# A change to a kernel

A Trainium2 kernel in Tile. Each change is traced through the code before it is run; then its result is given, and at the end why.

## The inputs

From the reference program:

~~~python
D_MODEL = 1024
BATCH = 1
SEQ = 256
DEPTH = 1
CHUNK = 64
D_MIX = D_MODEL
C_CONV = D_MIX // 4
CONV_WIDTH = 31
N_HEADS = 8
HEAD_DIM = 64
D_ATT = N_HEADS * HEAD_DIM
D_Q_LAT = 256
D_KV_LAT = 128
IDX_HEADS = 8
IDX_DIM = 64
TOPK_MAX = 256
Q_BLOCK = 128
C_POOL = D_MIX // 4
POOL_WINDOWS = (2, 4, 8, 16)
POOL_GROUP = C_POOL // 4
N_GROUPS = 4
EXPERTS_PER_GROUP = 8
N_EXPERTS = N_GROUPS * EXPERTS_PER_GROUP
D_EXPERT = 512
MOE_BLOCK = 128
EPS = 1e-6
IN_SPLITS = (C_CONV, C_CONV, D_Q_LAT, D_KV_LAT, IDX_HEADS * IDX_DIM, IDX_DIM, IDX_HEADS, C_POOL)
N_IN = sum(IN_SPLITS)
D_MIX_2 = D_MODEL
GDN_HEADS = 4
GDN_HEAD_DIM = 128
GDN_WIDTH = GDN_HEADS * GDN_HEAD_DIM
SC_WIDTH = D_MIX_2 - GDN_WIDTH
SC_GROUPS = 8
GDN_CONV = 4
SC_CONV = 3
D_FF = -(-8 * D_MODEL // (3 * 256)) * 256
RMS_EPS = 1e-6
L2_EPS = 1e-6
Q_OFF = 0
K_OFF = GDN_WIDTH
V_OFF = 2 * GDN_WIDTH
Z_OFF = 3 * GDN_WIDTH
A_OFF = 4 * GDN_WIDTH
BETA_OFF = A_OFF + GDN_HEADS
SCB_OFF = BETA_OFF + GDN_HEADS
def setup_inputs(seed=0):
    out = dict(first_inputs(seed))
    for name, value in second_inputs(seed + 1).items():
        if name != "x":
            out[name + "_2"] = value
    return out
def setup_inputs(seed=0):
    import zlib
    import numpy as np
    out = dict(_drawn_inputs(seed))
    spreads = {}
    factors = {'norm1_g': 3.602,
     'conv_b': 8.0,
     'conv_ln_g': 7.347,
     'conv_ln_b': 28.91,
     'q_norm_g': 8.0,
     'kv_norm_g': 5.277,
     'pool_scale': 3.126,
     'router_g_b': 64.0,
     'router_e_b': 38.137,
     'norm1_w_2': 5.738,
     'A_log_2': 2.834,
     'gdn_norm_w_2': 194.545,
     'norm2_w_2': 46.238,
     'norm_f_w_2': 7.767,
     'norm2_g': 4.396,
     'dt_bias_2': 3.642}
    for name, (base, spread) in spreads.items():
        noise = np.random.default_rng([zlib.crc32(name.encode()), seed]).standard_normal(out[name].shape)
        drawn = base * np.exp(spread * noise) if base else spread * noise
        out[name] = __import__('jax').numpy.asarray(drawn.astype(out[name].dtype))
    for name, factor in factors.items():
        out[name] = (out[name] * factor).astype(out[name].dtype)
    return out
~~~

## The kernel

This version passes the check below. Parts that the changes do not touch are left out, as marked.

~~~python
from contextlib import ExitStack
import numpy as np
import concourse.bass as bass
import concourse.tile as tile
from concourse import mybir
F32 = mybir.dt.float32
F32R = mybir.dt.float32r
BF = mybir.dt.bfloat16
I32 = mybir.dt.int32
U32 = mybir.dt.uint32
AF = mybir.ActivationFunctionType
OP = mybir.AluOpType
AX = mybir.AxisListType
PSUM = bass.MemoryType.PSUM
D = 1024
EPS = 1e-6
NEG = -1.0e38
GONE = -3.0e38
# ... lines 19 to 25 left out
PCOLS = [("c", 8), ("c2", 8), ("n1g", 8), ("n2g", 8), ("n1w2", 8), ("n2w2", 8), ("fg", 8), ("nf", 8),
         ("mb0", 16), ("mb1", 16), ("mb2", 16), ("ab0", 16), ("ab1", 16), ("ab2", 16), ("pk", 24),
         ("convk", 62), ("convb", 2), ("lng", 2), ("lnb", 2), ("qng", 2), ("kvg", 1),
         ("pscale", 2), ("router", 8 * 36), ("ab", 64), ("cqkv", 48), ("csh", 12)]
BCOLS = [("rbias", 36), ("alog", 4), ("dtb", 4), ("gnw", 128)]
KCOLS = [("ident", 128), ("tri", 128), ("io64", 64), ("io32", 32)]
GCOLS = [("btri", 128), ("bone", 128), ("half", 256), ("ist", 64), ("mk", 64), ("mkT", 64),
         ("m1", 64), ("m1T", 64), ("mT", 5 * 64)]
POFF, NP = _offsets(PCOLS)
BOFF, NB = _offsets(BCOLS)
KOFF, NK = _offsets(KCOLS)
GOFF, NG = _offsets(GCOLS)
def build(tc, A, dbg=None):
    nc = tc.nc
    ctx = ExitStack()
    dbg = dbg or {}
    def tap(name, ap):
        if name in dbg:
            nc.sync.dma_start(dbg[name], ap)
    con = ctx.enter_context(tc.tile_pool(name="con", bufs=1))
    ring = ctx.enter_context(tc.tile_pool(name="ring", bufs=4))
    res = ctx.enter_context(tc.tile_pool(name="res", bufs=1))
    early = ExitStack()
    ring2 = early.enter_context(tc.tile_pool(name="ring2", bufs=3))
    loads, tiles, index = [], {}, {}
    def want(name, shape, parts):
        index[name] = len(loads)
        loads.append((name, shape, parts))
    mw = A["mod_w"].rearrange("(p k) n -> p k n", k=8)
    aw = A["w_ada_2"].rearrange("(p k) n -> p k n", k=8)
    wi = A["w_in"].rearrange("(k p) n -> p k n", p=128)
    wo = A["w_out"].rearrange("(c p) n -> p c n", p=128)
    def mod_loads(name, w, c0):
# ... lines 59 to 76 stand in the diff
        w3e = A["exp_w3"][e].rearrange("(p k) f -> p k f", k=8)
        for k in range(0, 8, 4):
            want(f"w13_{e}_{k}", [128, 2, 4, 512],
                 [((slice(None), 0), w1e[:, k:k + 4]), ((slice(None), 1), w3e[:, k:k + 4])])
        want(f"w2_{e}", [128, 2, 2048],
             [(None, A["exp_w2"][e].rearrange("(h p c) n -> p h (c n)", h=2, c=2))])
    w2i = A["w_in_2"].rearrange("(k p) n -> p k n", p=128)
    BASE2 = dict(k=512, q=0, v=1024, z=1536, c=2568, h=3080, b=2056)
    def in2(n):
        want("w2i_" + n, [128, 8, 512], [(None, w2i[:, :, BASE2[n]:BASE2[n] + 512])])
    def ad(g, k):
        c0 = 2048 * g
        want(f"ada{g}_{k}", [128, 2, 2048], [(None, aw[:, k:k + 2, c0:c0 + 2048])])
    in2("k")
    in2("q")
    in2("v")
    ad(1, 0)
    in2("z")
    ad(1, 2)
    in2("c")
    ad(1, 4)
    in2("h")
    ad(1, 6)
    in2("b")
    for k in range(0, 8, 2):
        ad(2, k)
    wo2 = A["w_out_2"].rearrange("(c p) n -> p c n", p=128)
    for c in (4, 0):
        want(f"wo2_{c}", [128, 4, 1024], [(None, wo2[:, c:c + 4])])
# ... lines 106 to 108 left out
    for f in range(0, 2816, 512):
        n = min(512, 2816 - f)
        want(f"wg_{f}", [128, 8, n], [(None, wga[:, :, f:f + n])])
        want(f"wu_{f}", [128, 8, n], [(None, wup[:, :, f:f + n])])
        want(f"wd_{f}", [128, n // 128, 1024], [(None, wdn[:, f // 128:(f + n) // 128])])
    RING = 7
    nload = [0]
    def pump(upto):
        while nload[0] < min(upto, len(loads)):
# ... lines 118 to 121 left out
            t = rp.tile([128, 4096], F32, name="ring")
# ... lines 123 to 127 left out
            for sub, src in parts:
                dst = v if sub is None else v[sub]
                if len(src.shape) == 3 and len(dst.shape) == 2:
                    dst = dst.rearrange("p (a b) -> p a b", a=src.shape[1])
                nc.sync.dma_start(dst, src)
            tiles[name] = v
            nload[0] += 1
    def get(name):
        pump(index[name] + 1)
        return tiles[name]
# ... lines 138 to 140 left out
    ones = con.tile([128, 32], F32, name="ones")
    nc.gpsimd.memset(ones, 1.0)
    mhalf = con.tile([128, 8], F32, name="mhalf")
    nc.gpsimd.memset(mhalf, -0.5)
    def P(name, i=None, n=1):
        o, w = POFF[name]
        return par[:, o:o + w] if i is None else par[:, o + i:o + i + n]
# ... lines 148 to 153 left out
    ident = K("ident")
    x1T = res.tile([128, 8, 256], F32, name="x1T")
    fs = ExitStack()
    fr = fs.enter_context(tc.tile_pool(name="fr", bufs=1))
    fps = fs.enter_context(tc.tile_pool(name="fps", bufs=1, space=PSUM))
    def bank():
        return fps.tile([128, 512], F32, name="bank", bufs=6)
    def side():
        return fps.tile([128, 512], F32, name="side", bufs=1)
    def f4(name):
        return fr.tile([128, 1024], F32, name=name, tag="f4", bufs=6)
    X = [f4("X") for _ in range(2)]
# ... lines 166 to 170 left out
    nc.scalar.dma_start(brow, A["brow"].to_broadcast([128, NB]))
# ... lines 172 to 174 left out
    nc.vector.tensor_copy(cr, cs[:, :, :, None].to_broadcast([128, 2, 8, 32]))
    def mod_rows(name, which):
        ps = fps.tile([128, 512], F32, name="mod")
        for k in range(8):
            w = get(f"{name}_{k // 2 * 2}")
            for j in range(4):
                nc.tensor.matmul(ps[32 * j:32 * j + 32, :], cr[:, which, k, :], w[:, k % 2, 512 * j:512 * j + 512],
                                 start=(k == 0), stop=(k == 7))
        R = fr.tile([128, 512], F32, name="modR")
        nc.vector.tensor_copy(R, ps)
        return R
    def rsqrt(r, ss, scale):
        nc.vector.tensor_scalar(r, ss, scale, EPS, op0=OP.mult, op1=OP.add)
        nc.gpsimd.tensor_tensor(r, r, mhalf[:, :r.shape[1]], op=OP.pow)
    def row_cols(pool, bk, R):
        pt = bk()
        for b in range(4):
            nc.tensor.transpose(pt[:, 128 * b:128 * b + 128], R[:, 128 * b:128 * b + 128], ident)
        return pt
    def half_cols(pt, h):
        return pt.rearrange("p (b h j x) -> p h j b x", b=4, h=2, j=2)[:, h, :, :, 0]
    def c8(ap):
        return ap.rearrange("p (j b) -> p j b", j=2)
    def acc_start(halves_, name, which):
        for k in range(8):
            w = get(f"{name}_{k // 2 * 2}")
            sc = cs[:, which, k:k + 1]
            for s in range(2):
                r = slice(1024 * s, 1024 * s + 1024)
                acc = halves_[s]
                if k == 0:
                    nc.vector.tensor_scalar(acc, w[:, 0, r], sc, None, op0=OP.mult)
                else:
                    nc.vector.scalar_tensor_tensor(acc, w[:, k % 2, r], sc, acc, op0=OP.mult, op1=OP.add)
        return halves_
    def acc_cols(pool, bk, acc, pk=None):
        ps = bk()
        for j in range(4):
            if pk is None:
                src = acc[j // 2][:, 512 * (j % 2):512 * (j % 2) + 512]
            else:
                src = acc[pk].rearrange("q (p k) -> q k p", k=8)
                src = src[:, 4 * (j % 2):4 * (j % 2) + 4, :]
            nc.tensor.matmul(ps[32 * j:32 * j + 32, :], ones, src, start=True, stop=True)
        R = pool.tile([128, 512], F32, name="modR")
        nc.scalar.activation(R, ps, AF.Copy)
        return row_cols(pool, bk, R)
    def col_sums(pool, bk, items, nq):
        ps = bk()
        left, seen = {}, set()
        for q, _, _ in items:
            left[q] = left.get(q, 0) + 1
# ... lines 227 to 233 left out
        pt = ps[:, 256:512]
        for a in range(2):
            nc.tensor.transpose(pt[:, n * a:n * a + n], sr[:n, 128 * a:128 * a + 128], ident[:n, :n])
        return pt[:, :2 * n].rearrange("p (a q x) -> p a q x", a=2, q=nq)[:, :, :, 0]
    def tok_row(dst, col):
        for a in range(2):
            nc.tensor.transpose(dst[:, 128 * a:128 * a + 128], col[:, a:a + 1].to_broadcast([128, 128]), ident)
    def tools(pool):
        def split(src, a, b):
            v = []
            for n in ("wH", "wL"):
                w = pool.tile([128, 528], F32R, name=n, bufs=3)[:, :a * b]
                v.append(w.rearrange("p (a b) -> p a b", a=a) if a > 1 else w)
            d = [x.rearrange("p a (r c) -> p a r c", c=src.shape[-1]) if len(src.shape) == 4 else x for x in v]
            nc.scalar.activation(d[0], src, AF.Copy)
            nc.vector.tensor_sub(d[1], src, d[0])
            return v
        def prodT(ps, w, c0, h):
            if c0 is not None:
                w = w[:, :, c0:c0 + 128]
            for q in range(0, 8, 4):
                wH, wL = split(w[:, q:q + 4], 4, 128)
                for k in range(4):
                    nc.tensor.matmul(ps, wH[:, k], h[0][:, q + k], start=(q + k == 0), stop=False)
                    nc.tensor.matmul(ps, wL[:, k], h[0][:, q + k], start=False, stop=False)
                for k in range(4):
                    nc.tensor.matmul(ps, wH[:, k], h[1][:, q + k], start=False, stop=(q + k == 7))
        def down(pss, w, h, first, last):
            for k in range(8):
                if k % 4 == 0:
                    wH, wL = split(w[:, 128 * k:128 * k + 512], 1, 512)
                c = slice(128 * (k % 4), 128 * (k % 4) + 128)
                for i, (lw, rh) in enumerate(((wH, h[0]), (wH, h[1]), (wL, h[0]))):
                    nc.tensor.matmul(pss[k // 2][:, 256 * (k % 2):256 * (k % 2) + 256], lw[:, c], rh,
                                     start=first and i == 0 and k % 2 == 0, stop=last and i == 2,
                                     skip_group_check=True)
        return split, prodT, down
    ss1 = fr.tile([128, 2], F32, name="ss1")
    r1 = fr.tile([128, 2], F32, name="r1")
    xh = [f4("xh") for _ in range(2)]
    for a in range(2):
        nc.scalar.activation(xh[a], X[a], AF.Square, accum_out=ss1[:, a:a + 1])
    rsqrt(r1, ss1, 1.0 / D)
    for a in range(2):
        nc.vector.tensor_scalar(xh[a], X[a], r1[:, a:a + 1], None, op0=OP.mult)
    def transposed(src, kk, ps):
        for j in range(2):
            for a in range(2):
                c = 128 * (2 * kk + j)
                nc.tensor.transpose(ps[:, 256 * j + 128 * a:256 * j + 128 * a + 128], src[a][:, c:c + 128], ident)
        return ps
    R0 = mod_rows("mod0", 0)
    for kk in range(4):
        nc.scalar.activation(x1T[:, 2 * kk:2 * kk + 2], transposed(X, kk, bank()), AF.Copy)
    hps = [transposed(xh, kk, bank()) for kk in range(4)]
    pt = row_cols(fr, bank, R0)
    G1 = fr.tile([128, 8], F32, name="G1")
    S1 = fr.tile([128, 8], F32, name="S1")
    nc.vector.tensor_add(c8(G1), half_cols(pt, 1), c8(P("mb0", 8, 8)))
# ... lines 293 to 394 stand in the diff
                for j in range(2):
                    nc.tensor.matmul(ps[64 * j:64 * j + 64, a:a + 1], s[:, 128 * a + 64 * j:128 * a + 64 * j + 64],
                                     ones[:, 0:1], start=(n == 0 and a == 0), stop=(n == len(sqs) - 1),
                                     skip_group_check=True)
    def chan_rsqrt(sqs, scale):
        ps = bank()
        tok_sums(ps, sqs)
        r = fr.tile([128, 2], F32, name="cr_r", bufs=2)
        rsqrt(r, ps[:, 0:2], scale)
        tok_row(ps[:, 256:512], r)
        rb = fr.tile([128, 256], F32, name="rb", tag="q1", bufs=4)
        nc.scalar.activation(rb, ps[:, 256:512], AF.Copy)
        return rb
    def sq1(src):
        s = fr.tile([128, 256], F32, name="sq", tag="q1", bufs=4)
        nc.scalar.activation(s, src, AF.Square)
        return s
    psq = bank()
    for j in range(2):
        zT(psq[:, 256 * j:256 * j + 256], wc, 128 * j)
    rbq = chan_rsqrt([sq1(psq[:, 256 * j:256 * j + 256]) for j in range(2)], 1.0 / 256.0)
    for j in range(2):
        nc.vector.scalar_tensor_tensor(cqT[:, j], psq[:, 256 * j:256 * j + 256], P("qng", j), rbq,
                                       op0=OP.mult, op1=OP.mult)
    psk = bank()
# ... lines 420 to 425 stand in the diff
        for j in range(2):
            for i in range(2):
                nc.tensor.matmul(ps[:, 256 * j:256 * j + 256], wuq[:, i, 128 * (c + j):128 * (c + j) + 128],
                                 cqT[:, i], start=(i == 0), stop=(i == 1))
        nc.scalar.activation(qT[:, c:c + 2], ps, AF.Copy)
    kvt = fr.tile([128, 288], F32, name="kvt", tag="k2")[:, :256].rearrange("p (a c) -> p a c", a=2)
    ps = bank()
# ... lines 433 to 438 stand in the diff
        for i in range(2):
            for s in range(2):
                r = slice(64 * s, 64 * s + 64)
                nc.tensor.matmul(pss[s][:, 256 * i:256 * i + 256], wuk[r, c + i, :], qT[r, c + i, :],
                                 start=True, stop=True)
# ... lines 444 to 463 stand in the diff
        for a in (1, 0):
            S = 128 + 128 * a
            Lg[a] = f4("Lg").rearrange("p (h t) -> p h t", h=4)
            for h in range(0, 4, 2):
                ps = bank()
                for j in range(2):
                    nc.tensor.matmul(ps[:, 256 * j:256 * j + S], qaT[hh][:, h + j, 128 * a:128 * a + 128],
# ... lines 471 to 477 stand in the diff
                    nc.scalar.activation(Lg[a][:, j, :S], Lg[a][:, j, :S], AF.Exp, bias=nmx[:, a, j:j + 1],
                                         scale=0.125, accum_out=sm[:, a, j:j + 1])
                nc.vector.reciprocal(sm[:, a, h:h + 2], sm[:, a, h:h + 2])
                for j in range(h, h + 2):
                    nc.vector.tensor_scalar(Lg[a][:, j, :S], Lg[a][:, j, :S], sm[:, a, j:j + 1], None, op0=OP.mult)
        ctxT = f4("ctxT").rearrange("p (h t) -> p h t", h=4)
        for a in (1, 0):
            pc = bank()
            for b in range(a + 1):
                pp = bank()
                for j in range(4):
                    nc.tensor.transpose(pp[:, 128 * j:128 * j + 128], Lg[a][:, j, 128 * b:128 * b + 128], ident)
                pT = fr.tile([128, 512], F32, name="pT", tag="r2", bufs=3)
                if b:
                    nc.vector.tensor_copy(pT, pp)
                else:
                    nc.scalar.activation(pT, pp, AF.Copy)
                nc.tensor.matmul(pc, kvt[:, b], pT, start=(b == 0), stop=(b == a))
            nc.scalar.activation(ctxT[:, :, 128 * a:128 * a + 128], pc.rearrange("p (a b) -> p a b", a=4), AF.Copy)
        ps = bank()
        for j in range(2):
            for s in range(2):
                h = 2 * j + s
                nc.tensor.matmul(ps[64 * s:64 * s + 64, 256 * j:256 * j + 256],
# ... lines 502 to 525 stand in the diff
        else:
            nc.vector.scalar_tensor_tensor(V[:, 0], U[:, 0, t:t + 256], kc[0][t], V[:, 0], op0=OP.mult, op1=OP.add)
    psm = side()
    for j in range(2):
        for q in range(4):
            nc.tensor.matmul(psm[32 * q:32 * q + 32, :256], ones, V[:, j], start=(j == 0), stop=(j == 1))
    mean = fr.tile([128, 256], F32, name="mean", tag="q1", bufs=4)
    nc.scalar.activation(mean, psm[:, :256], AF.Copy, scale=1.0 / 256.0)
    for j in range(2):
        nc.vector.tensor_sub(V[:, j], V[:, j], mean)
    rbv = chan_rsqrt([sq1(V[:, j]) for j in range(2)], 1.0 / 256.0)
    for j in range(2):
        nc.vector.tensor_mul(V[:, j], V[:, j], rbv)
# ... lines 539 to 562 stand in the diff
    nc.vector.scalar_tensor_tensor(G2, G2, 1.0, P("n2g"), op0=OP.add, op1=OP.mult)
    nc.vector.tensor_add(c8(g2), half_cols(pt, 1), c8(P("mb2", 8, 8)))
    nc.vector.tensor_add(G2p, perm_cols(R, 0), P("pk", 8, 8))
    nc.vector.scalar_tensor_tensor(G2p, G2p, 1.0, P("pk", 16, 8), op0=OP.add, op1=OP.mult)
    rw = P("router").rearrange("p (k n) -> p k n", k=8)
    rwG = fr.tile([128, 8, 36], F32, name="rwG", tag="k2")
    nc.vector.tensor_mul(rwG, rw, G2[:, :, None].to_broadcast([128, 8, 36]))
    psb = side()
    for k in range(8):
        nc.tensor.matmul(psb[:, 0:36], S2[:, k:k + 1].to_broadcast([128, 128]), rw[:, k],
                         start=(k == 0), stop=(k == 7))
    rb2 = fr.tile([128, 36], F32, name="rb2")
    nc.vector.tensor_add(rb2, psb[:, 0:36], B("rbias"))
    w0, w1 = get("wout0"), get("wout1")
    po = [bank() for _ in range(4)]
    for n, c in enumerate((6, 7, 0, 1, 2, 3, 4, 5)):
        down(po, (w0 if c < 4 else w1)[:, c % 4], (mixT[0][:, c], mixT[1][:, c]), n == 0, n == 7)
    psl = bank()
    pst = bank()
    for k in range(8):
        nc.vector.scalar_tensor_tensor(x1T[:, k], po[k // 2][:, 256 * (k % 2):256 * (k % 2) + 256], g1[:, k:k + 1],
                                       x1T[:, k], op0=OP.mult, op1=OP.add)
    tap("x1T", x1T)
    tok_sums(pst, [sq1(x1T[:, k]) for k in range(8)])
    r2 = res.tile([128, 2], F32, name="r2")
    rsqrt(r2, pst[:, 0:2], 1.0 / D)
    for k in range(8):
        nc.tensor.matmul(psl[:36, :256], rwG[:, k], x1T[:, k], start=(k == 0), stop=(k == 7))
    lgT = fr.tile([128, 256], F32, name="lgT", tag="q1", bufs=4)[:36]
    nc.vector.tensor_copy(lgT, psl[:36, :256])
    L = res.tile([128, 2, 36], F32, name="L")
    for a in range(2):
        nc.tensor.transpose(psl[:, 256 + 36 * a:292 + 36 * a], lgT[:, 128 * a:128 * a + 128], ident[:36, :36])
        nc.vector.scalar_tensor_tensor(L[:, a], psl[:, 256 + 36 * a:292 + 36 * a], r2[:, a:a + 1], rb2,
                                       op0=OP.mult, op1=OP.add)
    R = mod_rows("ada0", 1)
    pt = row_cols(fr, side, R)
    nc.vector.tensor_add(c8(S3), half_cols(pt, 0), c8(P("ab0", 0, 8)))
    nc.vector.tensor_add(c8(G3), half_cols(pt, 1), c8(P("ab0", 8, 8)))
    nc.vector.scalar_tensor_tensor(G3, G3, 1.0, P("n1w2"), op0=OP.add, op1=OP.mult)
    tap("G3", G3)
    tap("S3", S3)
    tap("G2p", G2p)
    tap("S2p", S2p)
# ... lines 607 to 609 left out
    mps = ms.enter_context(tc.tile_pool(name="mps", bufs=1, space=PSUM))
# ... lines 611 to 613 left out
    for a in range(2):
        for b in range(2):
            ps = mps.tile([128, 512], F32, name="rt", tag=("tr", "gx", "hh", "yy")[2 * a + b])
            for j in range(4):
                nc.tensor.transpose(ps[:, 128 * j:128 * j + 128], x1T[:, 4 * b + j, 128 * a:128 * a + 128], ident)
            dst = xr[:, a, :, 64 * b:64 * b + 64]
            src = ps.rearrange("t (q k) -> t k q", k=8)
            if b:
                nc.vector.tensor_scalar(dst, src, r2[:, a:a + 1], None, op0=OP.mult)
            else:
                nc.scalar.activation(dst, src, AF.Copy, scale=r2[:, a:a + 1])
        nc.scalar.activation(xH[:, a], xr[:, a], AF.Copy)
        nc.gpsimd.tensor_sub(xL[:, a], xr[:, a], xH[:, a])
    gp = mo.tile([128, 2, 8], F32, name="gp")
    nc.gpsimd.memset(gp, -1.0e30)
# ... lines 629 to 638 left out
    nc.vector.tensor_tensor(goh, io32[:, None, 0:4].to_broadcast([128, 2, 4]),
                            gidx[:, :, None].to_broadcast([128, 2, 4]), op=OP.is_equal)
    nc.vector.tensor_scalar(goh, goh, -1.0, 1.0e30, op0=OP.add, op1=OP.mult)
    em = mo.tile([128, 2, 4, 8], F32, name="em")
    nc.vector.tensor_add(em, L[:, :, 4:36].rearrange("p a (g e) -> p a g e", g=4),
                         goh[:, :, :, None].to_broadcast([128, 2, 4, 8]))
# ... lines 645 to 652 left out
    nc.vector.tensor_tensor(oh, io32[:, None, None, :].to_broadcast([128, 2, 2, 32]),
                            eidx[:, :, :, None].to_broadcast([128, 2, 2, 32]), op=OP.is_equal)
# ... lines 655 to 658 left out
    prk = mps.tile([128, 3, 32], F32, name="prk", tag="hh")
# ... lines 660 to 675 left out
    nc.vector.tensor_sub(ex[:, :, 0:4], L[:, :, 0:4], gm[:, :, 0:1].to_broadcast([128, 2, 4]))
# ... lines 677 to 683 left out
    nc.vector.tensor_mul(oh, oh, gt[:, :, 0:2, None].to_broadcast([128, 2, 2, 32]))
    ga = mo.tile([128, 2, 32], F32, name="ga")
    nc.vector.tensor_add(ga, oh[:, :, 0], oh[:, :, 1])
    tap("rk", rk)
    tap("ga", ga)
    io64 = K("io64")
    def overflow(e, b):
# ... lines 691 to 699 left out
        ps = mps.tile([128, 8, 64], F32, name="gxo", tag="gx")
# ... lines 701 to 704 left out
        for k in range(8):
            nc.vector.tensor_scalar(xo[:, k], ps[:, k], G2p[:, k:k + 1], S2p[:, k:k + 1], op0=OP.mult, op1=OP.add)
        py = [mps.tile([128, 512], F32, name=f"yo{s}", tag=("yy", "acc0")[s]) for s in range(2)]
        for q in range(4):
            wt = mo.tile([128, 3, 1024], F32, name="wo")
            for i, n in enumerate(("exp_w1", "exp_w3")):
# ... lines 711 to 713 left out
            ph = mps.tile([128, 2, 64], F32, name="ho", tag="hh")
# ... lines 715 to 724 left out
        for a in range(2):
            nc.tensor.transpose(pm[:64, 128 * a:128 * a + 128], qg[:, a], ident)
        nc.vector.tensor_copy(mt[:64], pm[:64])
        for s in range(2):
            ys = mo.tile([128, 512], F32, name="yso", tag="YS", bufs=2)
            nc.vector.tensor_copy(ys[:64], py[s][:64])
            for j in range(4):
# ... lines 732 to 734 left out
                nc.vector.scalar_tensor_tensor(x1T[:, k], pd, g2[:, k:k + 1], x1T[:, k], op0=OP.mult, op1=OP.add)
# ... lines 736 to 741 left out
    def slots(b):
        Q = mo.tile([128, 2, 4, 64], F32R, name="Q", bufs=2)
        for a in range(2):
            nc.vector.tensor_tensor(Q[:, a], io64[:, None, :].to_broadcast([128, 4, 64]),
                                    rk[:, a, 4 * b:4 * b + 4, None].to_broadcast([128, 4, 64]),
# ... lines 747 to 749 left out
    def gather(b, k0, n):
        Q = Qs[b].rearrange("p a e i -> p a (e i)")
        ps = mps.tile([128, 2, 256], F32, name="gx", tag="gx")
        for k in range(k0, k0 + n):
            m = 0
            for src in (xH, xL):
                for a in range(2):
                    nc.tensor.matmul(ps[:, k - k0], src[:, a, k, :], Q[:, a], start=(m == 0), stop=(m == 3))
# ... lines 758 to 765 left out
    acc = [mps.tile([128, 2, 256], F32, name=f"acc{b}", tag=f"acc{b}") for b in range(4)]
    def hidden(e):
        ps = mps.tile([128, 2, 256], F32, name="hh", tag="hh")
# ... lines 769 to 779 left out
        ps = mps.tile([128, 256], F32, name="tm", tag="tr")
# ... lines 781 to 784 left out
    def act(e, ps):
        sl = mo.tile([128, 256], F32, name="sl", tag="sl", bufs=2)
        nc.scalar.activation(sl, ps[:, 0], AF.Silu)
        at = mo.tile([128, 2, 128], F32, name="at", bufs=2)
        nc.vector.tensor_mul(at, sl.rearrange("p (q c) -> p c q", c=2),
                             ps[:, 1].rearrange("p (q c) -> p c q", c=2))
        pt = mps.tile([128, 2, 128], F32, name="pt", tag="tr")
# ... lines 792 to 798 left out
        ps = mps.tile([128, 512], F32, name="yy", tag="yy")
# ... lines 800 to 821 left out
        ps = hidden(e)
# ... lines 823 to 855 left out
    t2 = ts.enter_context(tc.tile_pool(name="t2", bufs=1))
# ... lines 857 to 861 left out
    def q1(name, n=256):
        return t2.tile([128, 260], F32, name=name, tag="q1", bufs=7)[:, :n]
# ... lines 864 to 872 left out
    split, prodT, down = tools(t2)
    def normed(xT, G, rb, S):
        hH = t2.tile([128, 8, 256], F32R, name="hH")
# ... lines 876 to 898 left out
    ps = zb()
# ... lines 900 to 912 left out
    be = t2.tile([128, 2, 4], F32, name="be")
# ... lines 914 to 923 left out
    s2 = t2.tile([128, 2, 4], F32, name="s2")
# ... lines 925 to 938 left out
    nc.vector.tensor_scalar(be, be, 1.0, None, op0=OP.add)
    nc.vector.reciprocal(be, be)
    be8 = be.rearrange("p a h -> p (a h)")
    ps = gb()
# ... lines 943 to 964 left out
        ps = gb()
# ... lines 966 to 976 left out
        ps = zb()
# ... lines 978 to 1019 left out
        ps = gb()
# ... lines 1021 to 1029 left out
        ps = gb()
# ... lines 1031 to 1037 left out
    pk = gram(raw["k"], raw["k"])
# ... lines 1039 to 1042 left out
    def blocks(lhs, rhs):
        pss = [gb(), gb()]
# ... lines 1045 to 1050 left out
    for dst, src, mk in ((Tm, Lm, "m1"), (TT, LT, "m1T")):
# ... lines 1052 to 1076 left out
        ps = gb()
# ... lines 1078 to 1087 left out
        ps = gb()
# ... lines 1089 to 1128 left out
        ps = gb()
# ... lines 1130 to 1141 left out
        ps = zb()
# ... lines 1143 to 1145 left out
        ps = gb()
# ... lines 1147 to 1176 left out
        ps = gb()
# ... lines 1178 to 1186 left out
        ps = zb()
# ... lines 1188 to 1201 left out
        ps = zb()
# ... lines 1203 to 1207 left out
    pt = acc_cols(t2, gb, acc_start([m4("macc"), m4("macc")], "ada1", 1))
    nc.vector.tensor_add(c8(gt1), half_cols(pt, 0), c8(P("ab1", 0, 8)))
    nc.vector.tensor_add(c8(S4), half_cols(pt, 1), c8(P("ab1", 8, 8)))
    pt = acc_cols(t2, gb, acc_start([m4("macc"), m4("macc")], "ada2", 1))
# ... lines 1212 to 1230 left out
    pss = [zb() for _ in range(4)]
# ... lines 1232 to 1239 left out
    pss = [zb() for _ in range(4)]
# ... lines 1241 to 1280 left out
def _consts():
# ... lines 1282 to 1288 left out
    band = np.zeros((4, 256, 256), np.float64)
    for g, w in enumerate(WINDOWS):
        s = t[:, None]
        band[g] = ((s <= t[None]) & (s > t[None] - w)) / np.minimum(t[None] + 1, w)
        band[g] -= np.eye(256)
    b = np.stack([band[:, :128, :128], band[:, :128, 128:], band[:, 128:, 128:]], 1)
    band = b.transpose(2, 0, 1, 3).astype(np.float32)
    g = {n: np.zeros((128, w), np.float32) for n, w in GCOLS}
    same = p[:, None] // 64 == p[None] // 64
# ... lines 1298 to 1312 left out
def prepare(inputs):
# ... lines 1314 to 1317 left out
    def pk(v):
        return v.reshape(128, -1)
    def cp(v):
# ... lines 1321 to 1325 left out
    cols = dict(c=pk(a["c"]), c2=pk(a["c_2"]), n1g=cp(a["norm1_g"]), n2g=cp(a["norm2_g"]),
                n1w2=cp(a["norm1_w_2"]), n2w2=cp(a["norm2_w_2"]), fg=cp(a["final_g"]), nf=cp(a["norm_f_w_2"]),
                mb0=cp(mb[0]), mb1=cp(mb[1]), mb2=cp(mb[2]), ab0=cp(ab[0]), ab1=cp(ab[1]), ab2=cp(ab[2]),
                pk=np.concatenate([pk(mb[1][D:]), pk(mb[2][:D]), pk(a["norm2_g"])], 1),
                convk=a["conv_k"].T.reshape(2, 128, 31).transpose(1, 0, 2).reshape(128, 62),
                convb=cp(a["conv_b"]), lng=cp(a["conv_ln_g"]), lnb=cp(a["conv_ln_b"]),
                qng=cp(a["q_norm_g"]), kvg=cp(a["kv_norm_g"]), pscale=cp(a["pool_scale"]),
# ... lines 1333 to 1337 left out
    d = dict(
# ... lines 1339 to 1341 left out
        poolw=a["pool_w"].reshape(2, 128, 64).transpose(1, 0, 2),
# ... lines 1343 to 1348 left out
def kernel(**inputs):
# ... lines 1350 to 1353 left out
    A = {n: nc.dram_tensor(n, v.shape, mybir.dt.from_np(v.dtype), kind="ExternalInput").ap()
         for n, v in arrays.items()}
    A["out"] = nc.dram_tensor("out_0_dram", (256, D), F32, kind="ExternalOutput").ap()
# ... lines 1357 to 1360 left out
~~~

## The check

Each version is built for the chip and then run in the instruction-level simulator with its race detector on. The run must end, and the outputs must be finite and agree with the reference within bounds. A version can fail by a data race, a semaphore race, a deadlock, NaN or inf, wrong values, a read of memory that it has not written, or a refusal by the build. The simulator fills memory that was never written with NaN and refuses most reads of bytes that still belong to an earlier tile. Tile gives a tile its slot at its first write; tiles of one tag take their slots in the order in which the code first writes them, while other ready work may be reordered; a deadlock over slots is found when the kernel is built.

## Change 1, to the kernel above

~~~diff
--- before.py
+++ after.py
@@ -59,18 +59,18 @@
         for k in range(0, 8, 2):
             want(f"{name}_{k}", [128, 2, 2048], [(None, w[:, k:k + 2, c0:c0 + 2048])])
     mod_loads("mod0", mw, 0)
+    want("win_c", [128, 8, 384], [(None, wi[:, :, 512:896])])
     want("win_q", [128, 8, 512], [(None, wi[:, :, 896:1408])])
     want("win_k", [128, 8, 328], [(None, wi[:, :, 1408:1736])])
-    want("win_a", [128, 8, 512], [(None, wi[:, :, 0:512])])
-    want("win_c", [128, 8, 384], [(None, wi[:, :, 512:896])])
     want("small", [128, 3712],
          [((slice(None), slice(0, 1024)), A["w_uq"].rearrange("(c p) n -> p c n", p=128)),
           ((slice(None), slice(1024, 1536)), A["w_ukT"]), ((slice(None), slice(1536, 2048)), A["w_uv"]),
           ((slice(None), slice(2048, 2176)), A["poolw"]), ((slice(None), slice(2176, 3712)), A["band"])])
+    want("win_a", [128, 8, 512], [(None, wi[:, :, 0:512])])
     mod_loads("mod1", mw, 2048)
-    mod_loads("mod2", mw, 4096)
     want("wout0", [128, 4, 1024], [(None, wo[:, 0:4])])
     want("wout1", [128, 4, 1024], [(None, wo[:, 4:8])])
+    mod_loads("mod2", mw, 4096)
     mod_loads("ada0", aw, 0)
     for e in range(32):
         w1e = A["exp_w1"][e].rearrange("(p k) f -> p k f", k=8)
@@ -293,102 +293,22 @@
     nc.vector.scalar_tensor_tensor(G1, G1, 1.0, P("n1g"), op0=OP.add, op1=OP.mult)
     nc.vector.tensor_add(c8(S1), half_cols(pt, 0), c8(P("mb0", 0, 8)))
     hT = [fr.tile([128, 8, 256], F32R, name=n) for n in ("hH", "hL")]
+    hf = [f4("hf") for _ in range(2)]
+    fs_ = []
     for k in range(8):
         src = hps[k // 2][:, 256 * (k % 2):256 * (k % 2) + 256]
-        f = fr.tile([128, 256], F32, name="hf", tag="q1", bufs=4)
+        f = hf[k // 4][:, 256 * (k % 4):256 * (k % 4) + 256]
         nc.vector.tensor_scalar(f, src, G1[:, k:k + 1], S1[:, k:k + 1], op0=OP.mult, op1=OP.add)
-        nc.scalar.activation(hT[0][:, k], f, AF.Copy)
-        nc.vector.tensor_sub(hT[1][:, k], f, hT[0][:, k])
+        nc.scalar.activation(hT[0][:, k], src, AF.Identity, bias=S1[:, k:k + 1], scale=G1[:, k:k + 1])
+        fs_.append(f)
+    for k in range(8):
+        (nc.gpsimd if k % 4 > 1 else nc.vector).tensor_sub(hT[1][:, k], fs_[k], hT[0][:, k])
     split, prodT, down = tools(fr)
     def zT(ps, w, c0):
         prodT(ps, w, c0, hT)
-    wq, wk = get("win_q"), get("win_k")
-    qiT = f4("qiT").rearrange("p (c t) -> p c t", c=4)
-    kiT = fr.tile([128, 256], F32, name="kiT", tag="k1")
-    for c in range(0, 4, 2):
-        ps = bank()
-        for j in range(2):
-            zT(ps[:, 256 * j:256 * j + 256], wq, 128 * (c + j))
-        nc.scalar.activation(qiT[:, c:c + 2], ps, AF.Copy)
-    ps = bank()
-    zT(ps[:, :256], wk[:, :, None, 0:64].to_broadcast([128, 8, 2, 64]), None)
-    nc.scalar.activation(kiT, ps[:, :256], AF.Copy)
-    uw = fr.tile([128, 2, 264], F32, name="uw")
-    pss = [bank(), bank()]
-    for q in range(0, 8, 2):
-        wH, wL = split(wk[:, q:q + 2, 64:328], 2, 264)
-        for a in (1, 0):
-            r = slice(128 * a, 128 * a + 128)
-            for k in range(2):
-                for i, (hh, rw) in enumerate(((0, wH), (0, wL), (1, wH))):
-                    nc.tensor.matmul(pss[a][:, :264], hT[hh][:, q + k, r], rw[:, k],
-                                     start=(q + k + i == 0), stop=(q + k + i == 9))
-    for a in (1, 0):
-        nc.vector.tensor_scalar(uw[:, a, 0:8], pss[a][:, 0:8], float(512.0 ** -0.5), None, op0=OP.mult)
-        nc.scalar.activation(uw[:, a, 8:264], pss[a][:, 8:264], AF.Copy)
-    work = fr.tile([128, 2, 256], F32, name="work")
-    nc.gpsimd.memset(work, NEG)
-    acc = fr.tile([128, 2, 256], F32, name="accs", tag="s2")
-    for a in (1, 0):
-        S = 128 + 128 * a
-        rel = {}
-        for hp in range(0, 8, 4):
-            pss = [bank(), bank()]
-            for i in range(2):
-                for s in range(2):
-                    c = hp // 2 + i
-                    nc.tensor.matmul(pss[s][:, 256 * i:256 * i + S],
-                                     qiT[64 * s:64 * s + 64, c, 128 * a:128 * a + 128],
-                                     kiT[64 * s:64 * s + 64, :S], start=True, stop=True)
-            for s in range(2):
-                rt = fr.tile([128, 2, 256], F32, name="rel", tag="r2", bufs=3)
-                nc.scalar.activation(rt[:, :, :S], pss[s].rearrange("p (a b) -> p a b", a=2)[:, :, :S],
-                                     AF.Relu)
-                for i in range(2):
-                    rel[hp + 2 * i + s] = rt[:, i, :S]
-        for n, h in enumerate([0, 2, 1, 3, 4, 6, 5, 7]):
-            if n == 0:
-                nc.vector.tensor_scalar(acc[:, a, :S], rel[h], uw[:, a, h:h + 1], 0.0, op0=OP.mult, op1=OP.add)
-            elif n < 7:
-                nc.vector.scalar_tensor_tensor(acc[:, a, :S], rel[h], uw[:, a, h:h + 1], acc[:, a, :S],
-                                               op0=OP.mult, op1=OP.add)
-            else:
-                for q in range(2):
-                    V = 128 * a + 64 * q + 64
-                    r = slice(64 * q, 64 * q + 64)
-                    nc.vector.scalar_tensor_tensor(work[r, a, :V], rel[h][r, :V], uw[r, a, h:h + 1],
-                                                   acc[r, a, :V], op0=OP.mult, op1=OP.add)
-    tap("score", work)
-    wa = get("win_a")
-    U = fr.tile([128, 2, 286], F32, name="U")
-    nc.gpsimd.memset(U[:, :, 0:30], 0.0)
-    sg = fr.tile([128, 2, 256], F32, name="sg", tag="r2", bufs=3)
-    psg = bank()
-    for j in range(2):
-        zT(psg[:, 256 * j:256 * j + 256], wa, 256 + 128 * j)
-    nc.scalar.activation(sg, psg, AF.Sigmoid)
-    psv = bank()
-    for j in range(2):
-        zT(psv[:, 256 * j:256 * j + 256], wa, 128 * j)
-    nc.vector.tensor_mul(U[:, :, 30:], psv.rearrange("p (a b) -> p a b", a=2), sg)
-    V = fr.tile([128, 2, 256], F32, name="V")
-    kc = [[P("convk", 31 * j + t) for t in range(31)] for j in range(2)]
-    for t in range(31):
-        if t == 0:
-            nc.scalar.activation(V[:, 1], U[:, 1, 0:256], AF.Identity, bias=P("convb", 1), scale=kc[1][t])
-        else:
-            pr = fr.tile([128, 256], F32, name="cp", bufs=2)
-            nc.scalar.activation(pr, U[:, 1, t:t + 256], AF.Copy, scale=kc[1][t])
-            nc.gpsimd.tensor_add(V[:, 1], V[:, 1], pr)
     wc = get("win_c")
-    small = get("small")
-    wuq = small[:, 0:1024].rearrange("p (c n) -> p c n", c=2)
-    wuk = small[:, 1024:1536].rearrange("p (c n) -> p c n", c=4)
-    wuv = small[:, 1536:2048]
-    poolw = small[:, 2048:2176].rearrange("p (c n) -> p c n", c=2)
-    band = small[:, 2176:3712].rearrange("p (g b n) -> p g b n", g=4, b=3)
     cqT = fr.tile([128, 2, 256], F32, name="cqT", tag="r2", bufs=3)
-    kvT = fr.tile([128, 256], F32, name="kvT", tag="k1")
+    kvT = fr.tile([128, 256], F32, name="kvT")
     def tok_sums(ps, sqs):
         for n, s in enumerate(sqs):
             for a in range(2):
@@ -420,6 +340,36 @@
     zT(psk[:, :256], wc, 256)
     rbk = chan_rsqrt([sq1(psk[:, :256])], 1.0 / 128.0)
     nc.vector.scalar_tensor_tensor(kvT, psk[:, :256], P("kvg"), rbk, op0=OP.mult, op1=OP.mult)
+    wq, wk = get("win_q"), get("win_k")
+    qiT = f4("qiT").rearrange("p (c t) -> p c t", c=4)
+    kiT = fr.tile([128, 256], F32, name="kiT")
+    for c in range(0, 4, 2):
+        ps = bank()
+        for j in range(2):
+            zT(ps[:, 256 * j:256 * j + 256], wq, 128 * (c + j))
+        nc.scalar.activation(qiT[:, c:c + 2], ps, AF.Copy)
+    ps = bank()
+    zT(ps[:, :256], wk[:, :, None, 0:64].to_broadcast([128, 8, 2, 64]), None)
+    nc.scalar.activation(kiT, ps[:, :256], AF.Copy)
+    uw = fr.tile([128, 2, 264], F32, name="uw")
+    pss = [bank(), bank()]
+    for q in range(0, 8, 2):
+        wH, wL = split(wk[:, q:q + 2, 64:328], 2, 264)
+        for a in (1, 0):
+            r = slice(128 * a, 128 * a + 128)
+            for k in range(2):
+                for i, (hh, rw) in enumerate(((0, wH), (0, wL), (1, wH))):
+                    nc.tensor.matmul(pss[a][:, :264], hT[hh][:, q + k, r], rw[:, k],
+                                     start=(q + k + i == 0), stop=(q + k + i == 9))
+    for a in (1, 0):
+        nc.vector.tensor_scalar(uw[:, a, 0:8], pss[a][:, 0:8], float(512.0 ** -0.5), None, op0=OP.mult)
+        nc.scalar.activation(uw[:, a, 8:264], pss[a][:, 8:264], AF.Copy)
+    small = get("small")
+    wuq = small[:, 0:1024].rearrange("p (c n) -> p c n", c=2)
+    wuk = small[:, 1024:1536].rearrange("p (c n) -> p c n", c=4)
+    wuv = small[:, 1536:2048]
+    poolw = small[:, 2048:2176].rearrange("p (c n) -> p c n", c=2)
+    band = small[:, 2176:3712].rearrange("p (g b n) -> p g b n", g=4, b=3)
     qT = f4("qT").rearrange("p (c t) -> p c t", c=4)
     for c in range(0, 4, 2):
         ps = bank()
@@ -433,6 +383,71 @@
     for a in range(2):
         nc.tensor.transpose(ps[:, 128 * a:128 * a + 128], kvT[:, 128 * a:128 * a + 128], ident)
     nc.scalar.activation(kvt, ps[:, :256], AF.Copy)
+    def of(t, a):
+        return t[:, 0:256] if a else t[:, 256:384]
+    work = fr.tile([128, 384], F32, name="work")
+    nc.gpsimd.memset(work, NEG)
+    acc = fr.tile([128, 384], F32, name="accs", tag="s2")
+    for a in (1, 0):
+        S = 128 + 128 * a
+        rel = {}
+        for hp in range(0, 8, 4):
+            pss = [bank(), bank()]
+            for i in range(2):
+                for s in range(2):
+                    c = hp // 2 + i
+                    nc.tensor.matmul(pss[s][:, 256 * i:256 * i + S],
+                                     qiT[64 * s:64 * s + 64, c, 128 * a:128 * a + 128],
+                                     kiT[64 * s:64 * s + 64, :S], start=True, stop=True)
+            for s in range(2):
+                rt = fr.tile([128, 2, 256], F32, name="rel", tag="r2", bufs=3)
+                nc.scalar.activation(rt[:, :, :S], pss[s].rearrange("p (a b) -> p a b", a=2)[:, :, :S],
+                                     AF.Relu)
+                for i in range(2):
+                    rel[hp + 2 * i + s] = rt[:, i, :S]
+        for n, h in enumerate([0, 2, 1, 3, 4, 6, 5, 7]):
+            if n == 0:
+                nc.vector.tensor_scalar(of(acc, a), rel[h], uw[:, a, h:h + 1], 0.0, op0=OP.mult, op1=OP.add)
+            elif n < 7:
+                nc.vector.scalar_tensor_tensor(of(acc, a), rel[h], uw[:, a, h:h + 1], of(acc, a),
+                                               op0=OP.mult, op1=OP.add)
+            else:
+                for q in range(2):
+                    V = 128 * a + 64 * q + 64
+                    r = slice(64 * q, 64 * q + 64)
+                    nc.vector.scalar_tensor_tensor(of(work, a)[r, :V], rel[h][r, :V], uw[r, a, h:h + 1],
+                                                   of(acc, a)[r, :V], op0=OP.mult, op1=OP.add)
+    wa = get("win_a")
+    U = fr.tile([128, 2, 286], F32, name="U")
+    nc.gpsimd.memset(U[:, :, 0:30], 0.0)
+    sg = fr.tile([128, 2, 256], F32, name="sg", tag="r2", bufs=3)
+    psg = bank()
+    for j in range(2):
+        zT(psg[:, 256 * j:256 * j + 256], wa, 256 + 128 * j)
+    nc.scalar.activation(sg, psg, AF.Sigmoid)
+    psv = bank()
+    for j in range(2):
+        zT(psv[:, 256 * j:256 * j + 256], wa, 128 * j)
+    nc.vector.tensor_mul(U[:, :, 30:], psv.rearrange("p (a b) -> p a b", a=2), sg)
+    V = fr.tile([128, 2, 256], F32, name="V")
+    kc = [[P("convk", 31 * j + t) for t in range(31)] for j in range(2)]
+    for t in range(31):
+        if t == 0:
+            nc.scalar.activation(V[:, 1], U[:, 1, 0:256], AF.Identity, bias=P("convb", 1), scale=kc[1][t])
+        else:
+            pr = fr.tile([128, 256], F32, name="cp", bufs=2)
+            nc.scalar.activation(pr, U[:, 1, t:t + 256], AF.Copy, scale=kc[1][t])
+            nc.gpsimd.tensor_add(V[:, 1], V[:, 1], pr)
+    sbias = fr.tile([128, 384], F32, name="sbias", tag="s2")
+    for n in range(8):
+        for a in (1, 0):
+            S = 128 + 128 * a
+            m8 = fr.tile([128, 8], F32, name="m8", bufs=4)
+            nc.vector.max(m8, of(work, a))
+            nc.vector.match_replace(of(work, a), m8, of(work, a), GONE)
+    for a in (1, 0):
+        S = 128 + 128 * a
+        nc.vector.tensor_scalar(of(sbias, a), of(work, a), -2.0e38, -1.0e30, op0=OP.is_gt, op1=OP.mult)
     qaT = [f4("qaT").rearrange("p (h t) -> p h t", h=4) for _ in range(2)]
     for c in range(0, 4, 2):
         pss = [bank(), bank()]
@@ -444,20 +459,46 @@
         for s in range(2):
             nc.scalar.activation(qaT[c // 2][:, s:s + 3:2, :],
                                  pss[s].rearrange("p (a b) -> p a b", a=2), AF.Copy)
-    sbias = fr.tile([128, 2, 256], F32, name="sbias", tag="s2")
-    for n in range(8):
-        for a in (1, 0):
-            S = 128 + 128 * a
-            m8 = fr.tile([128, 8], F32, name="m8", bufs=4)
-            nc.vector.max(m8, work[:, a, :S])
-            nc.vector.match_replace(work[:, a, :S], m8, work[:, a, :S], GONE)
-    for a in (1, 0):
-        S = 128 + 128 * a
-        nc.vector.tensor_scalar(sbias[:, a, :S], work[:, a, :S], -2.0e38, -1.0e30, op0=OP.is_gt, op1=OP.mult)
     mixT = [fr.tile([128, 8, 256], F32R, name=n, tag=t) for n, t in (("mixH", "hH"), ("mixL", "hL"))]
     def mix_half(c, src):
         nc.scalar.activation(mixT[0][:, c], src, AF.Copy)
         nc.vector.tensor_sub(mixT[1][:, c], src, mixT[0][:, c])
+    g1 = fr.tile([128, 8], F32, name="g1")
+    g2 = res.tile([128, 8], F32, name="g2")
+    S2, G2 = (fr.tile([128, 8], F32, name=n) for n in ("S2", "G2"))
+    S2p, G2p = (res.tile([128, 8], F32, name=n) for n in ("S2p", "G2p"))
+    G3, S3 = (res.tile([128, 8], F32, name=n) for n in ("G3", "S3"))
+    def perm_cols(R, h):
+        pt = side()
+        for j in range(2):
+            for k in range(8):
+                q = 32 * (2 * h + j)
+                nc.tensor.matmul(pt[64 * j:64 * j + 64, k:k + 1], R.rearrange("q (p k) -> q k p", k=8)[:, k, :],
+                                 ident[:, q:q + 1], start=True, stop=True)
+        return pt[:, 0:8]
+    R = mod_rows("mod1", 0)
+    pt = row_cols(fr, side, R)
+    nc.vector.tensor_add(c8(g1), half_cols(pt, 0), c8(P("mb1", 0, 8)))
+    nc.vector.tensor_add(c8(S2), half_cols(pt, 1), c8(P("mb1", 8, 8)))
+    nc.vector.tensor_add(S2p, perm_cols(R, 1), P("pk", 0, 8))
+    for j in range(2):
+        ps = side()
+        for s in range(2):
+            g = 2 * j + s
+            o = ps[64 * s:64 * s + 64, :]
+            u0 = uw[:, 0, 8 + 64 * g:72 + 64 * g]
+            u1 = uw[:, 1, 8 + 64 * g:72 + 64 * g]
+            nc.tensor.matmul(o[:, 0:128], u0, band[:, g, 0], start=True, stop=True)
+            nc.tensor.matmul(o[:, 128:256], u0, band[:, g, 1], start=True, stop=False)
+            nc.tensor.matmul(o[:, 128:256], u1, band[:, g, 2], start=False, stop=True)
+        dT = fr.tile([128, 256], F32, name="dT", tag="q1", bufs=4)
+        nc.scalar.activation(dT, ps[:, :256], AF.Copy)
+        for s in range(2):
+            r = slice(64 * s, 64 * s + 64)
+            nc.tensor.matmul(ps[r, 256:], poolw[r, j, :], dT[r, :], start=True, stop=True)
+        yp = fr.tile([128, 256], F32, name="yp", tag="q1", bufs=4)
+        nc.vector.tensor_scalar(yp, ps[:, 256:], P("pscale", j), None, op0=OP.mult)
+        mix_half(6 + j, yp)
     for hh in range(2):
         Lg = {}
         mx, nmx, sm = (fr.tile([128, 2, 4], F32, name=n, bufs=2) for n in ("mx", "nmx", "sm"))
@@ -471,7 +512,7 @@
                                      kvT[:, :S], start=True, stop=True)
                 l2 = Lg[a][:, h:h + 2, :S]
                 nc.vector.tensor_add(l2, ps.rearrange("p (a b) -> p a b", a=2)[:, :, :S],
-                                     sbias[:, a, None, :S].to_broadcast([128, 2, S]))
+                                     of(sbias, a)[:, None, :].to_broadcast([128, 2, S]))
                 nc.vector.tensor_reduce(mx[:, a, h:h + 2], l2, AX.X, OP.max)
                 nc.vector.tensor_scalar(nmx[:, a, h:h + 2], mx[:, a, h:h + 2], -0.125, None, op0=OP.mult)
                 for j in range(h, h + 2):
@@ -502,24 +543,6 @@
                                  wuv[:, 256 * hh + 64 * h:256 * hh + 64 * h + 64], ctxT[:, h], start=True, stop=True)
         for j in range(2):
             mix_half(2 + 2 * hh + j, ps[:, 256 * j:256 * j + 256])
-    for j in range(2):
-        ps = side()
-        for s in range(2):
-            g = 2 * j + s
-            o = ps[64 * s:64 * s + 64, :]
-            u0 = uw[:, 0, 8 + 64 * g:72 + 64 * g]
-            u1 = uw[:, 1, 8 + 64 * g:72 + 64 * g]
-            nc.tensor.matmul(o[:, 0:128], u0, band[:, g, 0], start=True, stop=True)
-            nc.tensor.matmul(o[:, 128:256], u0, band[:, g, 1], start=True, stop=False)
-            nc.tensor.matmul(o[:, 128:256], u1, band[:, g, 2], start=False, stop=True)
-        dT = fr.tile([128, 256], F32, name="dT", tag="q1", bufs=4)
-        nc.scalar.activation(dT, ps[:, :256], AF.Copy)
-        for s in range(2):
-            r = slice(64 * s, 64 * s + 64)
-            nc.tensor.matmul(ps[r, 256:], poolw[r, j, :], dT[r, :], start=True, stop=True)
-        yp = fr.tile([128, 256], F32, name="yp", tag="q1", bufs=4)
-        nc.vector.tensor_scalar(yp, ps[:, 256:], P("pscale", j), None, op0=OP.mult)
-        mix_half(6 + j, yp)
     for t in range(31):
         if t == 0:
             nc.vector.tensor_scalar(V[:, 0], U[:, 0, 0:256], kc[0][t], P("convb", 0), op0=OP.mult, op1=OP.add)
@@ -539,24 +562,6 @@
         yv = fr.tile([128, 256], F32, name="yv", tag="q1", bufs=4)
         nc.scalar.activation(yv, V[:, j], AF.Silu, bias=P("lnb", j), scale=P("lng", j))
         mix_half(j, yv)
-    g1 = fr.tile([128, 8], F32, name="g1")
-    g2 = res.tile([128, 8], F32, name="g2")
-    S2, G2 = (fr.tile([128, 8], F32, name=n) for n in ("S2", "G2"))
-    S2p, G2p = (res.tile([128, 8], F32, name=n) for n in ("S2p", "G2p"))
-    G3, S3 = (res.tile([128, 8], F32, name=n) for n in ("G3", "S3"))
-    def perm_cols(R, h):
-        pt = side()
-        for j in range(2):
-            for k in range(8):
-                q = 32 * (2 * h + j)
-                nc.tensor.matmul(pt[64 * j:64 * j + 64, k:k + 1], R.rearrange("q (p k) -> q k p", k=8)[:, k, :],
-                                 ident[:, q:q + 1], start=True, stop=True)
-        return pt[:, 0:8]
-    R = mod_rows("mod1", 0)
-    pt = row_cols(fr, side, R)
-    nc.vector.tensor_add(c8(g1), half_cols(pt, 0), c8(P("mb1", 0, 8)))
-    nc.vector.tensor_add(c8(S2), half_cols(pt, 1), c8(P("mb1", 8, 8)))
-    nc.vector.tensor_add(S2p, perm_cols(R, 1), P("pk", 0, 8))
     R = mod_rows("mod2", 0)
     pt = row_cols(fr, side, R)
     nc.vector.tensor_add(c8(G2), half_cols(pt, 0), c8(P("mb2", 0, 8)))
~~~

### Trace

1. The diff, hunk by hunk.
 - Load list: `win_c` moves ahead of `win_q`; `small` ahead of `win_a`; `wout0`/`wout1` ahead of `mod2`. Touches ring slots only.
 - Input norm: `hf` leaves tag `q1` for two `f4` tiles; `hT[0]` now comes from PSUM by ScalarE; `hT[1]` is split between GpSimd and VectorE.
 - Latent q/kv norms move ahead of the index projections; `kvT` and `kiT` get their own tags instead of `k1`.
 - `work`, `accs`, `sbias` become [128, 384], addressed through `of(t, a)`.
 - Scores, GLU and half of the convolution move after `kvt`; top-k moves ahead of `qaT`.
 - `mod1` and the pooling block move ahead of the attention loop; `mod2` stays behind the convolution norm.

2. Load order by number: mod0 0–3, win_c 4, win_q 5, win_k 6, small 7, win_a 8, mod1 9–12, wout0 13, wout1 14, mod2 15–18, ada0 19–22. The gets run mod0, win_c, win_q, win_k, small, win_a, mod1, mod2, wout0, wout1, ada0. Does any load need a slot held by a tile that is read only after that load's own consumer? The seven slots are four in `ring` and three in `ring2`; the lines that choose the pool are left out. With a round of seven, load 14 can at worst wait for `small` (7). The last read of `small` is `wuv` in the attention loop, which needs loads up to 8 only. Loads 15–17 queue behind it, and `mod_rows("mod2", 0)` stands after attention.

3. The other end: loads 20 and 21 can at worst fall on the slots of 13 and 14, `wout0` and `wout1`. These are read in `down(po, ...)`, and `mod_rows("ada0", 1)` is written after that. Nothing in `down` needs ada0. The number of loads ahead of the experts is still 23, so any count-based switch of rings sees the same index. No cycle appears in the printed lines.

4. Tag `f4`, six slots, in order of first write: X0, X1, xh0, xh1, hf0, hf1, then qiT, qT, qaT0, qaT1, Lg, Lg, ctxT, Lg, Lg, ctxT. qiT takes X0's slot; X was last read by `transposed(X, ...)`. qT takes X1's. qaT0 and qaT1 take xh's, last read for `hps`. The first Lg pair takes hf0 and hf1, last read by the `tensor_sub` loop. The first ctxT takes qiT's slot, last read by the scores, which stand earlier in the code. The second Lg pair takes qT and qaT0; qaT0 belongs to hh = 0, finished. The last ctxT takes at worst qaT1's slot, read by the hh = 1 logits before it. Every reuse points backwards.

5. The values of `hT`. For k = 0, `f = hf[0][:, 0:256]`; k = 5 gives `hf[1][:, 256:512]`; k = 7 gives `hf[1][:, 768:1024]`. No overlap. ScalarE computes `scale*in + bias` with `G1`, `S1` columns, the same formula as the vector line. It may differ from `f` in the last bit, being one fused rounding. Does that bias the sum? `tensor_sub(hT[1][:, k], fs_[k], hT[0][:, k])` subtracts the hH really stored, so hH + hL still restores `f`. G1 and S1 are both written just above.

6. ScalarE and VectorE now both read the `hps` banks. The Trainium skill's PSUM page says reads against reads in one bank and quadrant collide. The two instructions read the same tile, and Tile serializes any same-bank pair of two engines within a tensor, so they take turns. GpSimd takes k = 2, 3, 6, 7; its operands `fs_[k]`, `hT[0]`, `hT[1]` are all SBUF, so the rule against GpSimd touching PSUM is not met. A float32 minus float32r is elementwise work on four-byte data; VectorE and GpSimd write disjoint columns, which Tile tracks. PSUM capacity: four `hps` plus `pt` make five of six banks.

7. Tag `r2`, three slots: cqT, then four rel for a = 1, four for a = 0, sg, then pT. cqT is read by the qT matmuls, written before the scores, so rt2 can take its slot. Does rt3 block? It needs rt0's slot, and rt0's readers (heads 0 and 2) are written later than rt3's activation. Those readers need rt0, `uw` and `acc` only, all ready without rt3; VectorE work can go ahead, release rt0, and the ScalarE write follows. The a = 0 round then needs rt1, rt2, rt3, whose readers need nothing from a = 0. sg comes after, and its bank `psg` holds one of six meanwhile. No cycle.

8. Index work on 384 columns. `of(t, 1)` is columns 0–255, `of(t, 0)` is 256–383. For a = 1, rel slices are 256 wide; for a = 0, 128 wide; shapes match `of(acc, a)`. The last head writes V = 192 and 256 for a = 1, 64 and 128 for a = 0, inside the views. Unwritten columns hold NEG from `nc.gpsimd.memset(work, NEG)`. `max` and `match_replace` see S columns as before. Both views of `sbias` are fully written, and `of(sbias, a)[:, None, :]` broadcasts to [128, 2, S], matching `l2`. The unused `S` assignments do no harm.

9. Tag `s2`: `accs` is last read by the head-7 line; `sbias` is first written after `match_replace` on `work`, which depends on it. One slot is enough. Name check: `V` is an integer inside the score loop and becomes the tile afterwards; nothing rebinds it before the second convolution.

10. Tags `hH`/`hL` with one slot each: `mixT` is now first written by `mix_half(6 + j, yp)` before attention. The last readers of `hT` are the two `zT` loops over `wa`, written before. So the mix writes wait on completed reads and no hT value is lost. All eight mix columns remain: 6, 7 by pooling, 2–5 by attention, 0, 1 by the convolution.

11. Names and `side`. `wuq`, `wuk`, `wuv`, `poolw`, `band` are set before the qT loop, ahead of each use; `uw` before pooling; `perm_cols` before its call. `cqT` and `kvT` need `wc`, fetched just before. `side` has one slot: `pt`, then `perm_cols`, then two pooling tiles, then `psm`; each is consumed before the next allocation. `modR` for mod1 is last read in `perm_cols(R, 1)`, before mod2. Up to the end of the pooling block, tag `q1` carries sq, sq, rb, sq, rb, dT, yp, dT, yp; four slots, each reader precedes the fifth tile after it.

12. Space: a separate `kiT` and `kvT` add 1024 bytes per partition; `work` and tag `s2` lose 512 each. The change is nil, and `hf` uses slots already reserved.

13. Weighing: no fault was met. The riskiest new access is the early write of `mixT` over `hT`, closed by the `zT(psv[...], wa, 128 * j)` loop standing before it; next is the paired read of `hps`, closed by same-tile serialization. Remaining doubt lies in the unseen `pump` lines and the tight `r2` slots. The forecast is that the version passes.

Verdict before the run: it passes the check (chance of passing: 83 in 100).

### Result

The version passed the check.

## Why change 1 passed

A near version deadlocked:

~~~text
DeadlockException: Deadlock detected!
Tile kiT_371 (needed by I-537, InstActivation from kernel.py::353) is waiting for a slot of tag 'k1' of pool 'fr' (bufs=1); all of that tag's slots are held by kvT_234.
Tile wH_748 (needed by I-750, InstActivation from kernel.py::248) is waiting for a slot of tag 'wH' (without tag= or offset=, a tile's tag is its name) of pool 'fr' (bufs=3); all of that tag's slots are held by wH_700, wH_716, wH_732.
Tile mixH_992 (needed by I-1083, InstActivation from kernel.py::463) is waiting for a slot of tag 'hH' of pool 'fr' (bufs=1); all of that tag's slots are held by hH_205.
[cut]
~~~

From that version to this one (the hunks that bear on the fault; 5 others are left out):

~~~diff
--- before.py
+++ after.py
@@ -309,5 +309,5 @@
     wc = get("win_c")
     cqT = fr.tile([128, 2, 256], F32, name="cqT", tag="r2", bufs=3)
-    kvT = fr.tile([128, 256], F32, name="kvT", tag="k1")
+    kvT = fr.tile([128, 256], F32, name="kvT")
     def tok_sums(ps, sqs):
         for n, s in enumerate(sqs):
@@ -343,5 +343,5 @@
     wq, wk = get("win_q"), get("win_k")
     qiT = f4("qiT").rearrange("p (c t) -> p c t", c=4)
-    kiT = fr.tile([128, 256], F32, name="kiT", tag="k1")
+    kiT = fr.tile([128, 256], F32, name="kiT")
     for c in range(0, 4, 2):
         ps = bank()
~~~

The riskiest place is the swapped pair `kvT` and `kiT`. In the passing kernel both used tag `k1` with one slot. `kiT` was written first and last read by the score matmuls, which do not need `kvT`, so `kvT` could follow it.

This change writes `kvT` first, beside `cqT`, while its last readers are still the logit matmuls `kvT[:, :S]`. `kiT` comes second. With a shared slot, `kiT` must wait for those logits to finish. The softmax of hh = 0 adds `of(sbias, a)`, which depends on the top-k of `work`, which depends on scores that read `kiT`. The logit matmuls of hh = 1, the last readers of `kvT`, take their `bank` slots in the order in which the code first writes them, behind the hh = 0 banks whose transposes read that softmax, so `kvT` cannot be released first.

The near version's message names this pair: `kiT_371`, needed by I-537, waits for tag `k1` (bufs=1), held by `kvT_234`. The wH and mixH lines are likely downstream. Dropping `tag="k1"` gives each tile its own slot. The deciding rule comes from the code and the message: a tag's slot goes to the next tile only after the holder's last reader. The narrowing of `work`, `accs` and `sbias` to 384 columns offsets the extra 1024 bytes per partition; whether the build fits without it is not run.

On a chip. No chip run of this version is shown, and a pass in the simulator leaves that open.

The trace in hindsight. The forecast was right. The recounts agree: the load numbers, the `f4` and `q1` orders, and a space change of nil.

The deciding place was not argued. Step 1 lists that `kvT` and `kiT` get their own tags, and step 12 counts only their bytes; no step asks what one shared slot would have done to the new order. Step 7 leaves out that the last `rel` tile of a = 0 waits for the first one of that round, which is harmless. Step 11 checks the readers against the fifth tile after each, but with four slots the fourth takes the slot; the readers precede that one too. Steps 2 and 3 rest on the left-out `pump` lines. The pass settles, for the simulator, the doubts over those lines and over `r2`.

To carry over. When a reorder swaps two tiles that share a one-slot tag, check whether the second tile's first write feeds, through any chain, the first tile's last reader; here the chain ran through scores, top-k, `sbias` and the `bank` slots of the logits.
